# A change to a kernel

A Trainium2 kernel in raw Bass. Each change is traced through the code before it is run; then its result is given, and at the end why.

## The inputs

From the reference program:

~~~python
D_MODEL = 1024
BATCH = 1
SEQ = 128
DEPTH = 2
DEC_BATCH = 1
DEC_SEQ = 256
PAST_LEN = 128
GRID_W = 64
N_EVEN = (DEPTH + 1) // 2
N_ODD = DEPTH // 2
RMS_EPS = 1e-6
NEG_INF = -1e30
SSD_INNER = D_MODEL
SSD_HEADDIM = 64
SSD_HEADS = SSD_INNER // SSD_HEADDIM
SSD_GROUPS = 2
SSD_STATE = 128
SSD_CONV = 5
SSD_CHUNK = 128
SSD_XBC = SSD_INNER + 2 * SSD_GROUPS * SSD_STATE
HY_CH = D_MODEL
HY_ORDER = 2
HY_SHORT = 3
HY_BANDS = 16
HY_FEAT = 1 + 2 * HY_BANDS
HY_HID = 64
HY_MIN_DECAY = abs(math.log(1e-2) / 1.5)
HY_MAX_DECAY = abs(math.log(1e-2) / 0.3)
EVEN_IN = SSD_INNER + SSD_XBC + SSD_HEADS + 3 * HY_CH
EVEN_OUT = SSD_INNER + HY_CH
HEAD_DIM = 64
NA_HEADS = D_MODEL // 128
NA_WIDTH = NA_HEADS * HEAD_DIM
NA_WIN_R = 8
NA_WIN_C = 16
NA_QCB = 16
NA_KCB = NA_QCB + NA_WIN_C
MLA_HEADS = D_MODEL // 128
MLA_Q_RANK = D_MODEL // 4
MLA_KV_RANK = D_MODEL // 8
MLA_NOPE = 64
MLA_ROPE = 32
MLA_V = 64
MLA_QK = MLA_NOPE + MLA_ROPE
ROPE_FREQS = MLA_ROPE // 4
MOE_GROUPS = 4
~~~

The reference program's inputs, by name, type and shape:

~~~text
x_prompt: float32 [1, 128, 1024]
x_sample: float32 [1, 256, 1024]
state_ssd: float32 [1, 1, 2, 16, 64, 128]
cache_na_k: float32 [1, 1, 8, 128, 64]
cache_na_v: float32 [1, 1, 8, 128, 64]
cache_mla_ckv: float32 [1, 1, 128, 128]
cache_mla_krope: float32 [1, 1, 128, 32]
c: float32 [1, 1024]
c_ctx: float32 [1024]
w_ada: float32 [2, 1024, 6144]
b_ada: float32 [2, 6144]
norm_mix: float32 [2, 1024]
norm_ffn: float32 [2, 1024]
norm_final: float32 [1024]
ev_w_in: float32 [1, 1024, 5648]
ev_conv_w: float32 [1, 5, 1536]
ev_conv_b: float32 [1, 1536]
ssd_A_log: float32 [1, 2, 16]
ssd_dt_bias: float32 [1, 2, 16]
ssd_d: float32 [1, 16]
ssd_norm: float32 [1, 1024]
hy_conv_w: float32 [1, 3, 3072]
hy_conv_b: float32 [1, 3072]
hy_w1: float32 [1, 33, 64]
hy_b1: float32 [1, 64]
hy_w2: float32 [1, 64, 64]
hy_b2: float32 [1, 64]
hy_w3: float32 [1, 64, 4096]
hy_freq: float32 [1, 2, 64]
hy_bias: float32 [1, 2, 1024]
ev_w_out: float32 [1, 2048, 1024]
od_w_in: float32 [1, 1024, 1952]
mla_q_norm: float32 [1, 256]
mla_w_uq: float32 [1, 256, 768]
mla_kv_norm: float32 [1, 128]
mla_w_ukv: float32 [1, 128, 1024]
na_rel_bias: float32 [1, 8, 15, 31]
od_w_out: float32 [1, 1024, 1024]
moe_w_gr: float32 [2, 1024, 4]
moe_b_gr: float32 [2, 4]
moe_w_er: float32 [2, 1024, 32]
moe_b_er: float32 [2, 32]
moe_w_gate: float32 [2, 32, 1024, 256]
moe_w_up: float32 [2, 32, 1024, 256]
moe_w_down: float32 [2, 32, 256, 1024]
~~~

## The kernel

This version passes the check below. Parts that the changes do not touch are left out, as marked.

~~~python
from contextlib import ExitStack
import math
import numpy as np
import concourse.bass as bass
from concourse import mybir
F32 = mybir.dt.float32
I32 = mybir.dt.int32
BF16 = mybir.dt.bfloat16
ALU = mybir.AluOpType
ACT = mybir.ActivationFunctionType
AX_X = mybir.AxisListType.X
P = 128
D = 1024
KD = D // P
LP, LS = 128, 256
T = LP + LS
NT = T // P
# ... lines 18 to 26 left out
AH, AD = 8, 64
GRID_W, WIN_R, WIN_C = 64, 8, 16
ROPE = 32
QK = AD + ROPE
QR = 256
E, PERG, NG, HID = 32, 8, 4, 256
CAP = 64
AHEAD = 2
PAIRS = E // 2
ROUNDS = T // CAP
BIG = 1e30
# ... lines 38 to 43 left out
def stream_plan():
# ... lines 45 to 52 left out
    second = [("od", b) for b in (3, 0, 1, 2)] + [("odout", b) for b in range(2)]
# ... lines 54 to 63 left out
def bank_plan():
    j = []
    def job(name, by, block=None, bank=None):
        j.append((name, by, block, bank))
# ... lines 68 to 76 left out
    def scaled(which, t, early=""):
# ... lines 78 to 148 left out
    def outward(name, which, l):
        for t in range(NT):
            for h in range(2):
                job((name, t, h), "dve", (name, 3 if l == 0 else h) if t == NT - 1 else None)
# ... lines 153 to 168 stand in the diff
    outward("wout", "ffn0", 0)
    moe(0)
    for t in range(NT):
        scaled("mix1", t)
# ... lines 173 to 202 left out
PLAN = bank_plan()
JOB = {n: i for i, (n, _, _, _) in enumerate(PLAN)}
# ... lines 205 to 210 left out
def bank_order():
    at, held, banks, prior = 7, {}, [], []
    for i, (_, _, _, bank) in enumerate(PLAN):
# ... lines 214 to 226 left out
for i, tile in enumerate(ROWS):
    at = 0
# ... lines 229 to 234 left out
C_ID, C_GT, C_LE, C_LT, C_GE, C_ONE = (i * P for i in range(6))
NCST = 6 * P
def host_constants():
# ... lines 238 to 264 left out
    mask = np.where(ok, 0.0, -BIG).astype(np.float32).reshape(2, P, LS)[:, ::-1]
    nf = ROPE // 4
    inv = 10000.0 ** (-np.arange(nf) / nf)
    pos = np.stack([np.arange(LS) // GRID_W, np.arange(LS) % GRID_W])
# ... lines 269 to 279 left out
def build_kernel(nc, A, K, outs):
    with ExitStack() as ctx:
        sems = {}
        def S(name):
            if name not in sems:
                sems[name] = ctx.enter_context(nc.semaphore(name))
            return sems[name]
# ... lines 287 to 289 left out
        xR = sb("xR", [P, NT, D])
        hT = sb("hT", [P, KD, T])
# ... lines 292 to 295 left out
        rstdw = sb("rstd", [P, 512])
# ... lines 297 to 299 left out
        sgn, eps = small[:, -5:-4], small[:, -4:-3]
        counti = sb("counti", [P, 1], I32)
        ar = sb("arena", [P, 19744])
        psum = ctx.enter_context(nc.psum_tensor("bank", [P, 8, 512], F32))
# ... lines 304 to 307 left out
        ident = cst[:, C_ID:C_ID + P]
        after, upto = cst[:, C_GT:C_GT + P], cst[:, C_LE:C_LE + P]
        before, since = cst[:, C_LT:C_LT + P], cst[:, C_GE:C_GE + P]
        ones = cst[:, C_ONE:C_ONE + P]
        def area(at, *shape):
            n = int(np.prod(shape))
            assert at + n <= 19744, (at, shape)
            v = ar[:, at:at + n]
            if len(shape) == 2:
                v = v.rearrange("p (a b) -> p a b", a=shape[0])
            if len(shape) == 3:
                v = v.rearrange("p (a b c) -> p a b c", a=shape[0], b=shape[1])
            return v
        prow = area(16000, 4, P)
        d2 = area(16512, 2)
        d8 = area(16514, P)
# ... lines 324 to 330 stand in the diff
        spare = scr[:, 511:512]
        gstage = area(14336, 2, 512)
        grow = area(18432, D)
# ... lines 334 to 336 left out
        xtok = area(7680, NT, D)
# ... lines 338 to 410 left out
        oT = hT
        xs = hview[:, 0:2048].rearrange("p (b n) -> p b n", b=2)
        sg = hview[:, 2048:2560].rearrange("p (b n) -> p b n", b=2)
# ... lines 414 to 420 stand in the diff
        ahead = [area(6144 + SLOT * i, SLOT) for i in range(3)]
        yg = [area(6144 + 2048 * t, 2, D) for t in range(NT)]
        gff = area(12288, 2, D)
        gfin = area(14336, D)
        wr = area(19456, KD, NG + E)
        slotrow = scr[:, 0:T]
        rbias = scr[:, T:T + NG + E]
        rsc_g, rsc_e = rsc[:, 1000:1012], rsc[:, 1020:1023]
        efirst, thr = small[:, 0:E], small[:, E:E + ROUNDS]
        tokin, tilestart = small[:, E + ROUNDS:E + ROUNDS + 1], small[:, E + ROUNDS + 1:E + ROUNDS + 1 + NT]
        tie = small[:, E + ROUNDS + 1 + NT:E + ROUNDS + 1 + NT + PERG]
        tbli = scr[:, 512:608].bitcast(I32)
        scati = rsc[:, 1100:1196].bitcast(I32)
# ... lines 434 to 438 left out
        NORMS = ["mix0", "ffn0", "mix1", "ffn1", "final"]
        MOD_AT = {"mix0": (0, 0), "ffn0": (0, 24), "mix1": (1, 0), "ffn1": (1, 24)}
        def cols(t):
            return slice(t * P, (t + 1) * P)
        def wide(h):
            return slice(h * 512, (h + 1) * 512)
        done = S("pe_done")
        taken = {x: S(x + "_took") for x in ("act", "dve", "act_first", "dve_first")}
        def full(eng, *name):
            eng.wait_ge(done, JOB[name] + 1)
        def took(eng, *name):
            i = JOB[name]
            if TAKER[i] == "none" and name[0] == "U":
                i += 1
            if TAKER[i] != "none":
                eng.wait_ge(taken[TAKER[i]], RANK[i])
        def bank(*name):
            return banks[BANK[JOB[name]]]
# ... lines 457 to 490 left out
        def expert_full(eng, l, n, s, part):
            if s is None:
                eng.wait_ge(S("afull%d_%d" % (l, part)), 16)
            else:
                m = ring_turn(n)
                eng.wait_ge(S("efull%d_%d" % (l, 3 * s + part)), 16 * ((m - s) // 2 + 1) if isinstance(n, int) else 8 * (m - s) + 16)
# ... lines 497 to 501 left out
        def _(sp):
            for t in range(NT):
                src = A["x_prompt"][0] if t == 0 else A["x_sample"][0, (t - 1) * P:t * P, :]
                sp.dma_start(xR[:, t, :], src).then_inc(S("x_in"), 16)
            def static_load(k, first_after_experts):
                s = k % NSLOT
                if k >= NSLOT and not first_after_experts:
                    sp.wait_ge(done, LAST_USE[LOADS[k - NSLOT]] + 1)
                sp.dma_start(block_view(LOADS[k]), block_source(LOADS[k])).then_inc(S("full%d" % s), 16)
            def expert_source(l, pair, part):
                name = ("moe_w_gate", "moe_w_up", "moe_w_down")[part]
                src = A[name][l].rearrange("(q e) (p k) n -> q p e (k n)", e=2, p=P)
                return src[pair] if isinstance(pair, int) else src[bass.ds(pair, 1)].rearrange("q p e m -> (q p) e m")
# ... lines 515 to 521 stand in the diff
                    sp.wait_ge(S("cache_out"), 64)
                sp.dma_start(halves(ahead[part]), expert_source(l, AHEAD, part)).then_inc(S("afull%d_%d" % (l, part)), 16)
            def first_load(l, m, part):
                s = 3 * m + part
                last = max(k for k in range(len(FIRST) if l == 0 else len(LOADS)) if k % NSLOT == s)
                if l == 0 and s in HY_SLOTS:
                    sp.wait_ge(done, JOB[("inv", *HYO[-1], 1, 3)] + 1)
                elif l == 1 and s >= 3:
                    sp.wait_ge(done, JOB[(("vm", 3), LAST_SCORES_NA, LAST_MIXED)[s - 3]] + 1)
                else:
                    sp.wait_ge(done, LAST_USE[LOADS[last]] + 1)
                sp.dma_start(halves(expert_part(m, part)), expert_source(l, m, part)).then_inc(S("efull%d_%d" % (l, s)), 16)
            def next_load(l, n, s, pair):
                gone = ring_turn(n) - 2
                gone = gone + 1 if isinstance(n, int) and gone < AHEAD else gone + 2
                for part in range(3):
                    sp.wait_ge(S("gu_done%d" % l) if part < 2 else S("down_done%d" % l), gone)
                    sp.dma_start(halves(expert_part(s, part)), expert_source(l, pair, part)).then_inc(S("efull%d_%d" % (l, 3 * s + part)), 16)
            def expert_loads(l):
                if l == 0:
                    ahead_load(l, 0)
# ... lines 543 to 549 stand in the diff
                else:
# ... lines 551 to 560 stand in the diff
                with sp.Fori(2, r - 1) as i:
                    for b in range(2):
                        next_load(l, 2 * i + b + 1, b, (2 * i + b + 1) % PAIRS)
                next_load(l, 2 * r - 1, 0, PAIRS - 1)
                return r
            n1 = len(FIRST)
            for k in range(n1):
                if k == 1:
                    sp.wait_ge(S("rows_in"), 16 * sum(len(t) for t in ROWS))
                    sp.wait_ge(S("small_in"), 16 * 2)
                static_load(k, False)
            r = expert_loads(0)
            for k in range(n1, len(LOADS)):
                s = k % NSLOT
                gone = 2 * r - (1 if s >= 3 else 0)
                sp.wait_ge(S("down_done0") if s % 3 == 2 else S("gu_done0"), gone)
                if k >= n1 + 3:
                    sp.wait_ge(S("yg%d" % (NT - 1)), 16)
# ... lines 579 to 581 left out
        def _(pe):
            state = {"i": 0}
            def open_bank(*name):
                i = state["i"]
                assert PLAN[i][0] == name, (PLAN[i][0], name)
                state["i"] += 1
                if PRIOR[i] is not None:
                    took(pe, *PLAN[PRIOR[i]][0])
                return banks[BANK[i]]
            def mm(out, lhsT, rhs, start, stop_):
                return nc.tensor.matmul(out, lhsT, rhs, start=start, stop=stop_, skip_group_check=True)
            def tr(out, in_):
                n = in_.shape[0]
                return nc.tensor.transpose(out, in_, ident[0:n, 0:n])
# ... lines 596 to 603 left out
            def ada(l, b0):
                for b in (b0, b0 + 1):
                    ps = open_bank("adaw", l, b)
                    first = ADA_ENDS[min(e for e in ADA_ENDS if e >= (l, b))]
                    at = 22 - 2 * (b - first)
# ... lines 609 to 629 left out
            def sum_squares(which, src, n):
                ps = open_bank("ss", which)
                for k in range(n):
                    pe.wait_ge(S("sq"), sq_base(which) + k + 1)
                    last = mm(ps[:, 0:T], ones, src[:, k, :], k == 0, k == n - 1)
                last.then_inc(done, 1)
# ... lines 636 to 645 stand in the diff
                took(pe, "xn", which, t, 1)
            pe.wait_ge(S("cst_in"), 16)
            pe.wait_ge(S("rows_in"), 16 * sum(len(t) for t in ROWS))
            for i in range(4):
                ps = open_bank("par", i)
                tr(ps[:, 0:NROWS[i]], prow[0:NROWS[i], i, :]).then_inc(done, 1)
            ps = open_bank("par", 4)
            pe.wait_ge(S("d8"), 1)
            tr(ps[:, 0:KD], d8[0:KD, :]).then_inc(done, 1)
            for t in range(NT):
                scaled("mix0", t)
# ... lines 657 to 696 left out
            for t in range(NT):
# ... lines 698 to 700 left out
                mm(ps[:, 2 * HEADS:4 * HEADS], ones, dta[:, t, :, :].rearrange("p d h -> p (d h)"), True, True).then_inc(done, 1)
# ... lines 702 to 721 left out
            def decays(step, t, q):
# ... lines 723 to 725 left out
                mm(ps[:, :], before, rb.rearrange("p h l -> p (h l)"), False, True).then_inc(done, 1)
                if t:
                    ps = open_bank("cs", t, q, 0)
                    mm(ps[:, :], ones, rf.rearrange("p h l -> p (h l)"), True, True).then_inc(done, 1)
                    ps = open_bank("cs", t, q, 1)
                    mm(ps[:, :], ones, rb.rearrange("p h l -> p (h l)"), True, True).then_inc(done, 1)
# ... lines 732 to 827 left out
            def outward(name, l, n, act_at, weight):
                which = "ffn%d" % l
                for t in range(NT):
                    for h in range(2):
                        ps = open_bank(name, t, h)
                        for k in range(n):
# ... lines 834 to 836 left out
                            last = mm(ps[:, :], act_at(k)[:, cols(t)], w, k == 0, k == n - 1)
                        last.then_inc(done, 1)
                        if h == 0 and t:
# ... lines 840 to 854 stand in the diff
                    ps = open_bank("htk", l, t, h)
                    for c in range(4):
                        last = tr(ps[:, cols(c)], hT[:, h * 4 + c, cols(t)])
                    last.then_inc(done, 1)
            outward("wout", 0, 2 * KD, lambda k: szT[:, k, :] if k < KD else hyT[:, k - KD, :],
# ... lines 860 to 889 stand in the diff
                for b in range(8):
                    took(pe, *held[b])
                state["i"] += 1
# ... lines 893 to 895 left out
                def turn(n, b):
                    pe.wait_ge(S("gather%d_%d" % (l, b)), 16 * ((n - b) // 2 + 1) if isinstance(n, int) else 8 * (n - b) + 16)
                    if not (isinstance(n, int) and n == 0):
                        pe.wait_ge(s["x_act"], n)
                        pe.wait_ge(s["x_dve"], n)
                    v = xs[:, b, :].rearrange("p (m k) -> p k m", k=KD)
                    for k in range(KD):
                        last = tr(banks[k // 4][:, (k % 4) * P:(k % 4 + 1) * P], v[:, k, :])
                    last.then_inc(s["x_ps"], 1)
# ... lines 905 to 928 left out
                def down(n, b):
# ... lines 930 to 935 left out
                    w = expert_part(rs, 2).rearrange("p (e k n) -> p e k n", e=2, n=D)
                    x = hidT[:, b, :].rearrange("p (k m) -> p k m", k=2)
                    for half in range(2):
                        for k in range(2):
                            for e in range(2):
                                last = mm(banks[5 + half][e * CAP:(e + 1) * CAP, :], x[:, k, e * CAP:(e + 1) * CAP],
                                          w[:, e, k, half * 512:(half + 1) * 512], k == 0, k == 1)
                    last.then_inc(s["down_done"], 1)
                def steps(i):
# ... lines 945 to 952 stand in the diff
                turn(1, 1)
                turn_hidden(0, 0)
# ... lines 955 to 974 left out
            for c in range(8):
# ... lines 976 to 978 left out
                if c == 2:
# ... lines 980 to 982 left out
                    mm(ps[:, 0:T], ones, sqkv, True, True).then_inc(done, 1)
# ... lines 984 to 987 left out
            tr(ps[0:QK, P:2 * P], kr96).then_inc(done, 1)
# ... lines 989 to 991 left out
            tr(ps[:, P:P + QK], latT[0:QK, 3, 0:P]).then_inc(done, 1)
# ... lines 993 to 1083 left out
        def _(act):
            A_ = nc.scalar.activation
            act.dma_start(cst[:, :], K["k_cst"]).then_inc(S("cst_in"), 16)
            for i, tile in enumerate(ROWS):
                at = 0
                for name, n in tile:
# ... lines 1090 to 1096 left out
                    act.dma_start(prow[at:at + n, i, :], src).then_inc(S("rows_in"), 16)
                    at += n
            def root(which, width):
                full(act, "ss", which)
                A_(rstd, bank("ss", which)[:, 0:T], ACT.Sqrt, bias=eps[:, 0:1], scale=1.0 / width).then_inc(taken["act"], 1)
            squared = [0]
            def squares(t, h):
                A_(unread, xR[:, t, wide(h)], ACT.Square, scale=D ** -0.5, accum_out=nsum[:, t, h:h + 1]).then_inc(S("xsq"), 1)
                squared[0] += 1
                act.wait_ge(S("xsq"), squared[0])
                if h == 0:
                    A_(nsum[:, t, 0:1], nsum[:, t, 0:1], ACT.Identity, bias=eps[:, 0:1]).then_inc(S("xsq"), 1)
                    squared[0] += 1
# ... lines 1110 to 1115 stand in the diff
                act.wait_ge(S("gain"), i + 1)
                full(act, "xn", which, t, 0)
                for c in range(4):
                    last = A_(hT[:, c, cols(t)], bank("xn", which, t, 0)[:, cols(c)], ACT.Identity, scale=gmod[:, i, c, v:v + 1],
                              bias=mod[:, l, chunk0 + c, v:v + 1])
                last.then_inc(taken["act_first" if i == 0 else "act"], 1)
            def ada(l, b0):
                if (l, b0 + 1) in ADA_ENDS:
# ... lines 1124 to 1126 left out
                    A_(ada_rows, bank("adaw", l, b0 + 1)[:, :], ACT.Copy).then_inc(taken["act"], 1)
# ... lines 1128 to 1134 left out
            for i in range(4):
                full(act, "par", i)
                A_(par[:, i * P:i * P + NROWS[i]], bank("par", i)[:, 0:NROWS[i]], ACT.Copy).then_inc(taken["act"], 1)
            full(act, "par", 4)
            A_(par[:, PAR["ssd_d"]:PAR["ssd_d"] + KD], bank("par", 4)[:, 0:KD], ACT.Copy).then_inc(taken["act"], 1)
            took(act, "par", 4)
            act.wait_ge(S("const"), 1)
            conditions(0)
            act.wait_ge(S("x_in"), 16 * NT)
            A_(spare, eps[:, 0:1], ACT.Sqrt)
# ... lines 1145 to 1150 stand in the diff
            for t in range(NT):
                take_scaled("mix0", t)
            for c in range(KD):
                full(act, "z", c)
                A_(szT[:, c, :], bank("z", c)[:, 0:T], ACT.Silu).then_inc(taken["act"], 1)
# ... lines 1156 to 1162 left out
            for c in range(KX + 1):
                if c < KX:
# ... lines 1165 to 1169 left out
                    A_(cpad[:, c % 2, 2 * PAD + LP:2 * PAD + T], ps[:, LP:T], ACT.Copy).then_inc(taken["act"], 1)
# ... lines 1171 to 1175 left out
            for t in range(NT):
                for half in range(2):
                    full(act, "xtk", t, half)
                    A_(xtok[:, t, half * 512:(half + 1) * 512], bank("xtk", t, half)[:, :], ACT.Copy).then_inc(taken["act"], 1)
                full(act, "btk", t)
                A_(btok[:, t, :], bank("btk", t)[:, 0:2 * STATE], ACT.Copy).then_inc(taken["act"], 1)
            for d in range(2):
                for g in range(2):
                    full(act, "sinit", d, g)
                    A_(sent[:, 3 * d, g * 512:(g + 1) * 512], bank("sinit", d, g)[:, :], ACT.Copy).then_inc(taken["act"], 1)
            for t in range(NT):
                full(act, "wt", t)
                A_(wexp[:, t, :], bank("wt", t)[:, 0:64], ACT.Exp).then_inc(taken["act"], 1)
            for d in range(2):
                for g in range(2):
# ... lines 1191 to 1194 left out
                    A_(stout, bank("st0", d, g)[:, :].rearrange("p (c n) -> p c n", c=4), ACT.Copy).then_inc(taken["act"], 1)
# ... lines 1196 to 1201 left out
            for t in range(NT):
                for q in range(4):
# ... lines 1204 to 1206 left out
                    A_(expE.rearrange("p h l -> p (h l)"), bank("E", t, q)[:, :], ACT.Exp).then_inc(taken["act"], 1)
                    if t:
                        if step > 4:
                            full(act, "y", *divmod(step - 1, 4))
                        for d, ct in enumerate((ctf, ctb)):
                            full(act, "cs", t, q, d)
                            A_(ct.rearrange("p h l -> p (h l)"), bank("cs", t, q, d)[:, :], ACT.Exp).then_inc(taken["act"], 1)
# ... lines 1214 to 1220 left out
            for c in range(3 * KD):
# ... lines 1222 to 1228 left out
                A_(hpad[:, c % 2, 2 + LP:2 + T], ps[:, LP:T], ACT.Copy).then_inc(taken["act"], 1)
# ... lines 1230 to 1236 left out
                if (c // KD, c % KD) == GATES_AFTER:
                    for l in range(2):
                        full(act, "gr", l)
                        A_(gstage[0:KD, l, :], bank("gr", l)[0:KD, :], ACT.Copy).then_inc(taken["act"], 1)
# ... lines 1241 to 1245 left out
            for turn_, (b, o) in enumerate(HYO):
                for t in range(NT):
# ... lines 1248 to 1250 left out
                    A_(ut[:, t, :], bank("utk", b, o, t)[:, :], ACT.Copy).then_inc(taken["act"], 1)
                for s in range(2):
                    for k in range(s + 1):
# ... lines 1254 to 1256 left out
                        A_(hh[s][1][:, k, :], bank("H", b, o, s, k, 1)[:, :], ACT.Copy).then_inc(taken["act"], 1)
            def moe(l):
                which, name = "ffn%d" % l, ("wout", "odout")[l]
                for t in range(NT):
                    for h in range(2):
                        took(act, name, t, h)
                        if t == 0 and h == 0:
                            A_(spare, eps[:, 0:1], ACT.Sqrt)
# ... lines 1265 to 1273 stand in the diff
                    took(act, "htk", l, t, 1)
                    act.dma_start(rows_d[l][cols(t), :], htok[:, t, :]).then_inc(S("rows_out"), 16)
                act.wait_ge(S("gl"), l + 1)
# ... lines 1277 to 1279 left out
                A_(spare, eps[:, 0:1], ACT.Silu)
# ... lines 1281 to 1283 left out
                def take_rows(n, b):
                    act.wait_ge(s["x_ps"], n + 1)
                    A_(xsT[:, b, 0:512], banks[0][:, :], ACT.Copy).then_inc(s["x_act"], 1)
# ... lines 1287 to 1291 left out
                def take_hidden(n, b):
# ... lines 1293 to 1295 left out
                    A_(hidT[:, b, :], banks[4][:, 0:HID], ACT.Copy).then_inc(s["ht_act"], 1)
                def take_down(n, b, stored):
                    act.wait_ge(s["down_done"], n + 1)
                    act.wait_ge(S("stored%d_%d" % (l, b)), stored)
                    A_(ob[:, b, 0:512], banks[5][:, :], ACT.Copy).then_inc(s["d_act"], 1)
                take_rows(0, 0)
                take_gate(0, 0)
                take_rows(1, 1)
                take_hidden(0, 0)
                with act.Fori(0, r - 1) as i:
# ... lines 1306 to 1330 stand in the diff
                A_(latT[0:m, c, :], bank("lat", c)[0:m, 0:T], ACT.Copy).then_inc(taken["act"], 1)
            took(act, "lat", 2)
            for k in range(2):
                A_(sqq[:, k, :], latT[:, k, :], ACT.Square).then_inc(S("sq"), 1)
            A_(sqkv, latT[:, 2, :], ACT.Square).then_inc(S("sq"), 1)
            for c in range(8):
                full(act, "qk", c)
                dst = qT[:, c, :] if c < 4 else kT[:, c - 4, 0:T]
                A_(dst, bank("qk", c)[:, 0:T], ACT.Copy).then_inc(taken["act"], 1)
                if c == 2:
                    root("q", QR)
                    full(act, "ss", "kv")
                    A_(rkv, bank("ss", "kv")[:, 0:T], ACT.Sqrt, bias=eps[:, 0:1], scale=1.0 / P).then_inc(taken["act"], 1)
# ... lines 1344 to 1347 left out
            last.then_inc(taken["act"], 1)
            full(act, "ckvtok")
            A_(ckto, bank("ckvtok")[:, 0:P], ACT.Copy)
            A_(krto, bank("ckvtok")[:, P:P + QK], ACT.Copy).then_inc(taken["act"], 1)
# ... lines 1352 to 1354 left out
            for h in range(AH):
                full(act, "qm", h)
                A_(qmT[0:QK, h, :], bank("qm", h)[0:QK, 0:T], ACT.Copy).then_inc(taken["act"], 1)
                full(act, "km", h)
                A_(kmT[0:AD, h, :], bank("km", h)[0:AD, :], ACT.Copy).then_inc(taken["act"], 1)
            for t in range(4):
                full(act, "vm", t)
                A_(vm[:, t, :], bank("vm", t)[:, :], ACT.Copy).then_inc(taken["act"], 1)
            for t in range(NT):
                full(act, "v", t)
                A_(vtok[:, t, :], bank("v", t)[:, :], ACT.Copy).then_inc(taken["act"], 1)
            full(act, "ktok")
            A_(ktok, bank("ktok")[:, :], ACT.Copy).then_inc(taken["act"], 1)
            full(act, "kctx")
            A_(kT[:, :, T:T + P], bank("kctx")[:, :].rearrange("p (c n) -> p c n", c=4), ACT.Copy).then_inc(taken["act"], 1)
# ... lines 1370 to 1372 left out
            def exps(n):
                kind, i, g = TURNS[n]
                b, w = n % 3, (1 if i == "p" else 3) * P
                scale = (AD if kind == "na" else QK) ** -0.5
# ... lines 1377 to 1379 left out
                for a in range(2):
                    A_(prob[b][:, a, 0:w], bank("score", n, a)[:, 0:w], ACT.Exp, bias=nrows[:, b, 1, a:a + 1], scale=scale,
                       accum_out=nrows[:, b, 2, a:a + 1]).then_inc(taken["act"], 1)
            def take_turned(n):
# ... lines 1384 to 1387 left out
                A_(probT[n % 2][:, 0, 0:w], bank("turned", n, 0)[:, 0:w], ACT.Copy).then_inc(taken["act"], 1)
            def take_mixed(n):
# ... lines 1390 to 1392 left out
                A_(oT[:, (0 if kind == "na" else 4) + g, q0:q0 + P], bank("mixed", n)[:, 0:P], ACT.Copy).then_inc(taken["act"], 1)
# ... lines 1394 to 1401 left out
            for t in range(NT):
                dst = outs[0][0] if t == 0 else outs[1][0, (t - 1) * P:t * P, :]
                for h in range(2):
                    act.wait_ge(S("fin%d" % t), h + 1)
                    act.dma_start(dst[:, wide(h)], xR[:, t, wide(h)]).then_inc(S("y_out"), 16)
# ... lines 1407 to 1409 left out
        def _(dve):
            TT, TS, STT = nc.vector.tensor_tensor, nc.vector.tensor_scalar, nc.vector.scalar_tensor_tensor
            COPY, RED = nc.vector.tensor_copy, nc.vector.tensor_reduce
# ... lines 1413 to 1416 left out
            def take(ins):
                ins.then_inc(taken["dve"], 1)
# ... lines 1419 to 1422 left out
            def ada(l, b0):
                if (l, b0 + 1) in ADA_ENDS:
# ... lines 1425 to 1429 left out
                    take(TT(mod[:, l, 4 * first:4 * (first + n), :].rearrange("p (b m) v -> p b m v", m=4), sums,
# ... lines 1431 to 1439 left out
                    op0=add, op1=mult).then_inc(S("gain"), 1)
                dve.wait_ge(S("gain"), i + 1)
# ... lines 1442 to 1452 stand in the diff
                full(dve, "xn", which, t, 1)
                for c in range(4):
                    last = TS(hT[:, 4 + c, cols(t)], bank("xn", which, t, 1)[:, cols(c)], gmod[:, i, 4 + c, v:v + 1],
                              mod[:, l, chunk0 + 4 + c, v:v + 1], mult, add)
                last.then_inc(taken["dve_first" if i == 0 else "dve"], 1)
            def add_gated(name, l, t, h):
# ... lines 1459 to 1463 left out
                take(TT(xR[:, t, wide(h)], xR[:, t, wide(h)], ps[:, :], add))
# ... lines 1465 to 1468 left out
            COPY(d8[0:KD, :].rearrange("c (h r) -> c h r", h=2), over(d2[0:KD, :], HDIM)).then_inc(S("d8"), 1)
# ... lines 1470 to 1489 left out
            TS(dtw[:, 2, :], dtw[:, 1, :], 1.0, None, add).then_inc(S("dt_one"), 1)
# ... lines 1491 to 1544 left out
            def weigh(step, t, q):
                hs, mdec = slice(4 * q, 4 * q + 4), mdecs[step % 2]
                TT(mdec, over(cbf[:, q // 2, :], 4, False), over(dts[:, 0, t, hs], P), mult)
                link(TT(m2, over(cbb[:, q // 2, :], 4, False), over(dts[:, 1, t, hs], P), mult))
                link(TT(mdec, mdec, m2, add))
# ... lines 1550 to 1580 left out
            def filter_args(i):
# ... lines 1582 to 1593 left out
                TS(a, a, 3.1415925, -3.1415925, ALU.min, ALU.max).then_inc(S("farg"), 1)
# ... lines 1595 to 1615 left out
            TS(hsQ, hsP, sgn[:, 0:1], None, mult).then_inc(S("hs"), 1)
            dve.wait_ge(S("hypar0_in"), 16 * 5)
            dve.wait_ge(S("gates_out"), 16 * 2)
            for turn_, (b, o) in enumerate(HYO):
# ... lines 1620 to 1645 left out
                for s in range(2):
                    a0, a1 = SEGS[s]
                    for c in range(4):
                        full(dve, "inv", b, o, s, c)
                        dst = (p1T if o == 0 else hyT)[:, b * 4 + c, a0:a1]
                        take(TT(dst, dst, bank("inv", b, o, s, c)[:, 0:(s + 1) * P], mult))
            def first_of(out, values, top, n):
                v = rsc[:, 1200:1200 + NT * n].rearrange("p (t n) -> p t n", t=NT)
                m = rsc[:, 1300:1300 + NT]
                link(TT(v, values, over(top, n), ALU.is_ge))
                link(TT(v, v, over(tie[:, 0:n], NT, False), mult))
                link(RED(m, v, AX_X, ALU.max))
                link(TT(out, v, over(m, n), ALU.is_equal))
            def moe(l):
                which, name = "ffn%d" % l, ("wout", "odout")[l]
                lg = rsc[:, 0:108].rearrange("p (t n) -> p t n", t=NT)
                gl, el = lg[:, :, 0:NG], lg[:, :, NG:NG + E]
# ... lines 1663 to 1683 stand in the diff
                pr = rsc[:, 200:296].rearrange("p (t g j) -> p t g j", t=NT, g=NG)
                for t in range(NT):
                    last = TT(pr[:, t], el[:, t, :].rearrange("p (g j) -> p g j", g=NG), over(go[:, t, :], PERG), mult)
                link(last)
                es = rsc[:, 300:324].rearrange("p (t j) -> p t j", t=NT)
                o1 = rsc[:, 330:354].rearrange("p (t j) -> p t j", t=NT)
                o2 = rsc[:, 360:384].rearrange("p (t j) -> p t j", t=NT)
                e2 = rsc[:, 390:414].rearrange("p (t j) -> p t j", t=NT)
                link(RED(es, pr.rearrange("p t g j -> p t j g"), AX_X, add))
                link(RED(m1, es, AX_X, ALU.max))
# ... lines 1694 to 1704 left out
                TT(rmask, ohs[:, 0], ohs[:, 1], add).then_inc(S("chosen"), 1)
                for c in range(2):
                    STT(out=rtok[:, c, :, :, 0], in0=over(tilestart, E), scalar=float(T * c), in1=ohs[:, c], op0=add, op1=mult)
                    last = TS(rtok[:, c, :, :, 1], ohs[:, c], tokin[:, 0:1], None, mult)
                link(last)
                dve.wait_ge(S("ge"), l + 1)
                link(RED(gs_, rsc_g.rearrange("p (t g) -> p t g", t=NT), AX_X, add))
                dve.wait_ge(S("ee"), l + 1)
                link(TS(w_, rsc_e, 1.0, None, add))
                link(TT(w_, w_, gs_, mult))
                link(nc.vector.reciprocal(ysw[:, 0:NT], w_))
                link(TT(ysw[:, NT:2 * NT], ysw[:, 0:NT], rsc_e, mult))
                full(dve, "pos", l)
                pps = bank("pos", l)[:, 0:NT * E].rearrange("p (t e) -> p t e", t=NT)
# ... lines 1719 to 1753 stand in the diff
                def take_rows(n, b):
                    dve.wait_ge(s["x_ps"], n + 1)
                    COPY(xsT[:, b, 512:1024], banks[1][:, :]).then_inc(s["x_dve"], 1)
# ... lines 1757 to 1761 left out
                def take_down(n, b, stored):
                    dve.wait_ge(s["down_done"], n + 1)
                    dve.wait_ge(S("stored%d_%d" % (l, b)), stored)
                    COPY(ob[:, b, 512:1024], banks[6][:, :]).then_inc(s["d_dve"], 1)
                take_rows(0, 0)
                take_up(0, 0)
                take_rows(1, 1)
                with dve.Fori(0, r - 1) as i:
# ... lines 1770 to 1777 stand in the diff
                take_down(n, 1, 16 * (r - 1))
                def combine(t):
                    v = min(t, 1)
# ... lines 1781 to 1786 left out
                    for h in range(2):
                        TT(xR[:, t, wide(h)], xR[:, t, wide(h)], yg[t][:, 0, wide(h)], add).then_inc(S("xup"), 1)
# ... lines 1789 to 1794 left out
            def top_scores(n):
                kind, i, g = TURNS[n]
                b, w = n % 3, (1 if i == "p" else 3) * P
                scale = (AD if kind == "na" else QK) ** -0.5
# ... lines 1799 to 1804 left out
                TS(nrows[:, b, 1, :], nrows[:, b, 0, :], -scale, None, mult).then_inc(S("negm"), 1)
# ... lines 1806 to 1832 left out
            COPY(kmT[AD:QK, :, 0:T], over(latT[AD:QK, 3, :], AH, False)).then_inc(S("roped"), 1)
# ... lines 1834 to 1867 left out
        def _(pool):
# ... lines 1869 to 1914 left out
            def moe(l):
# ... lines 1916 to 1923 left out
                dma(wr[:, :, 0:NG], A["moe_w_gr"][l].rearrange("(k p) n -> p k n", p=P)).then_inc(sem, 16)
                dma(wr[:, :, NG:NG + E], A["moe_w_er"][l].rearrange("(k p) n -> p k n", p=P)).then_inc(sem, 16)
                dma(rbias[:, 0:NG], A["moe_b_gr"][l].partition_broadcast(P)).then_inc(sem, 16)
                dma(rbias[:, NG:NG + E], A["moe_b_er"][l].partition_broadcast(P)).then_inc(sem, 16)
                dma(slotrow, K["k_slots"]).then_inc(sem, 16)
# ... lines 1929 to 1935 stand in the diff
                    if not (isinstance(n, int) and n < 2):
                        pool.wait_ge(S("x_ps%d" % l), n - 1)
                    pool.wait_ge(S("table"), l + 1)
                    at = tbli[:, n:n + 1] if isinstance(n, int) else tbli[:, bass.ds(n, 1)]
                    need = pool.to_reg(n + 1)
                    nc.gpsimd.tensor_copy(idxc[:, b:b + 1], at).then_inc(S("idx%d" % l), 1)
                    pool.wait_ge(S("rows_out"), 16 * NT * (l + 1))
                    pool.wait_ge(S("idx%d" % l), need)
                    nc.gpsimd.indirect_dma_start(xs[:, b, :], None, rows_d[l], bass.IndirectOffsetOnAxis(ap=idxc[:, b:b + 1], axis=0),
                                                 bounds_check=T - 1, oob_is_err=False)\
                        .then_inc(S("gather%d_%d" % (l, b)), 16)
# ... lines 1947 to 1953 stand in the diff
                    pool.wait_ge(S("sidx%d" % l), need)
                    nc.gpsimd.indirect_dma_start(outs_d[l], bass.IndirectOffsetOnAxis(ap=idxc[:, 2 + b:3 + b], axis=0), ob[:, b, :], None,
                                                 bounds_check=2 * T - 1, oob_is_err=False)\
# ... lines 1957 to 1972 left out
                pool.wait_ge(S("table"), l + 1)
# ... lines 1974 to 2035 left out
~~~

## The check

Each version is built for the chip and then run in the instruction-level simulator with its race detector on. The run must end, and the outputs must be finite and agree with the reference within bounds. A version can fail by a data race, a semaphore race, a deadlock, NaN or inf, wrong values, a read of memory that it has not written, or a refusal by the build. The simulator fills memory that was never written with NaN and refuses most reads of bytes that still belong to an earlier tile.

## Change 1, to the kernel above

~~~diff
--- before.py
+++ after.py
@@ -153,16 +153,20 @@
                 if h == 0 and t:
                     scaled(which, t - 1)
                     if t == 2:
-                        job(("rt", l, 0), "dve")
-        job(("rt", l, 1), "dve")
+                        job(("rt", l, 0), "act")
+        job(("lg", l, 0), "dve")
+        job(("rt", l, 1), "act")
         scaled(which, 2)
+        job(("lg", l, 1), "dve")
     def moe(l):
-        for t in range(2):
+        def by_token(t):
             for h in range(2):
                 job(("htk", l, t, h), "act")
-        job(("rt", l, 2), "dve")
-        for h in range(2):
-            job(("htk", l, 2, h), "act")
+        by_token(0)
+        job(("rt", l, 2), "act")
+        by_token(1)
+        job(("lg", l, 2), "dve")
+        by_token(2)
         job(("pos", l), "dve")
         job(("tbl", l), "dve")
         job(("MOE", l), "none")
@@ -324,7 +328,8 @@
         conds = (area(18944, KD, 54), area(13848, KD, 54))
         pick = scr[:, 512:536]
         ada_rows = rstdw[:, :]
-        diag = (rstdw[:, 0:P], rstdw[:, P:2 * P])
+        lgT = (rstdw[:, 0:P], rstdw[:, P:2 * P])
+        xn = {w: area(8192 if w == "mix0" else 14336, NT, D) for w in ("mix0", "ffn0", "mix1", "ffn1")}
         unread = rstdw[:, 2 * P:4 * P].bitcast(BF16)
         nsum = scr[:, 618:624].rearrange("p (t h) -> p t h", t=NT)
         nrs = small[:, -3:]
@@ -414,7 +419,7 @@
         hid = hview[:, 2560:3072].rearrange("p (b n) -> p b n", b=2)
         xsT, hidT, ob = area(0, 2, D), area(2048, 2, HID), area(2560, 2, D)
         htok = area(0, NT, D)
-        onehot = area(3072, NT, T // 2).bitcast(BF16)
+        onehots = [area(at, NT, T // 2).bitcast(BF16) for at in (3072, 3968)]
         rmask = area(3648, NT, E)
         rtok = area(3744, 2, NT * E).bitcast(BF16).rearrange("p c (t e x) -> p c t e x", t=NT, x=2)
         rsc = area(4608, 1500)
@@ -515,7 +520,9 @@
             def halves(dst):
                 return dst.rearrange("p (e m) -> p e m", e=2)
             def ahead_load(l, part):
-                if l == 0:
+                if part == 2:
+                    sp.wait_ge(done, JOB[("xn", "ffn%d" % l, NT - 1, 1)] + 1)
+                elif l == 0:
                     sp.wait_ge(done, JOB[("utk", *HYO[-1], NT - 1) if part == 0 else ("inv", *HYO[-1], 1, 3)] + 1)
                 else:
                     sp.wait_ge(done, JOB[LAST_MIXED] + 1)
@@ -543,7 +550,6 @@
                     first_load(l, 1, 0)
                     first_load(l, 1, 1)
                     ahead_load(l, 1)
-                    ahead_load(l, 2)
                     for part in range(3):
                         first_load(l, 0, part)
                     first_load(l, 1, 2)
@@ -551,10 +557,11 @@
                     first_load(l, 0, 0)
                     for part in range(3):
                         first_load(l, 1, part)
-                    for part in range(3):
+                    for part in range(2):
                         ahead_load(l, part)
                     for part in (1, 2):
                         first_load(l, 0, part)
+                ahead_load(l, 2)
                 for n in range(AHEAD + 1, AHEAD + 3):
                     next_load(l, n, ring_turn(n) % 2, n)
                 r = trips(sp, l)
@@ -636,10 +643,9 @@
             def scaled(which, t):
                 for h in range(2):
                     ps = open_bank("xn", which, t, h)
-                    if h == 0:
-                        pe.wait_ge(S("diag"), NT * NORMS.index(which) + t + 1)
+                    pe.wait_ge(S("xn%d" % h), NT * NORMS.index(which) + t + 1)
                     for c in range(4):
-                        last = mm(ps[:, cols(c)], xR[:, t, cols(4 * h + c)], diag[t % 2], True, True)
+                        last = tr(ps[:, cols(c)], xn[which][:, t, cols(4 * h + c)])
                     last.then_inc(done, 1)
             def mixer_input(which, t=NT - 1):
                 took(pe, "xn", which, t, 0)
@@ -840,15 +846,21 @@
                             scaled(which, t - 1)
                             if t == 2:
                                 router(l, 0)
+                logits(l, 0)
                 router(l, 1)
                 scaled(which, 2)
+                logits(l, 1)
             def router(l, t):
                 ps = open_bank("rt", l, t)
                 pe.wait_ge(S("router_in%d" % l), 16 * 5)
                 mixer_input("ffn%d" % l, t)
                 for k in range(KD):
-                    last = mm(ps[:, 0:NG + E], hT[:, k, cols(t)], wr[:, k, :], k == 0, k == KD - 1)
+                    last = mm(ps[0:NG + E, 0:P], wr[:, k, :], hT[:, k, cols(t)], k == 0, k == KD - 1)
                 last.then_inc(done, 1)
+            def logits(l, t):
+                ps = open_bank("lg", l, t)
+                took(pe, "rt", l, t)
+                tr(ps[:, 0:NG + E], lgT[t % 2][0:NG + E, :]).then_inc(done, 1)
             def by_token(l, t):
                 mixer_input("ffn%d" % l, t)
                 for h in range(2):
@@ -860,30 +872,26 @@
                     lambda k, h: (k // 4, block_view(("wout", k // 4))[:, k % 4, wide(h)]))
             def moe(l):
                 by_token(l, 0)
+                router(l, 2)
                 by_token(l, 1)
-                router(l, 2)
+                logits(l, 2)
                 by_token(l, 2)
                 ps = open_bank("pos", l)
                 pe.wait_ge(S("chosen"), l + 1)
-                for t in range(NT):
-                    for u in range(t):
-                        mm(ps[:, t * E:(t + 1) * E], ones, rmask[:, u, :], u == 0, False)
-                    mm(ps[:, t * E:(t + 1) * E], before, rmask[:, t, :], t == 0, True)
-                for t in range(NT):
-                    last = mm(ps[:, NT * E:(NT + 1) * E], ones, rmask[:, t, :], t == 0, t == NT - 1)
-                last.then_inc(done, 1)
+                mask = rmask.rearrange("p t e -> p (t e)")
+                mm(ps[:, 0:NT * E], before, mask, True, False)
+                mm(ps[:, NT * E:(NT + 1) * E], ones, mask[:, 0:E], True, False)
+                mm(ps[:, E:(NT + 1) * E], ones, mask, False, False)
+                mm(ps[:, 2 * E:(NT + 1) * E], ones, mask[:, 0:2 * E], False, True).then_inc(done, 1)
                 ps = open_bank("tbl", l)
                 for c in range(2):
                     pe.wait_ge(S("onehot"), 2 * l + c + 1)
                     for r in range(ROUNDS):
                         for par_ in range(2):
                             for t in range(NT):
-                                at = 2 * PAIRS * (c * ROUNDS + r)
-                                o = ps[par_ * CAP:(par_ + 1) * CAP, at:at + 2 * PAIRS]
+                                o = ps[par_ * CAP:(par_ + 1) * CAP, 2 * PAIRS * r:2 * PAIRS * (r + 1)]
                                 rhs = rtok[:, c, t, :, :].rearrange("p (q e) x -> p e q x", e=2)[:, par_, :, :]
-                                last = mm(o, onehot[:, t, r * CAP:(r + 1) * CAP], rhs, t == 0, t == NT - 1)
-                    if c == 0:
-                        last.then_inc(S("tbl0"), 1)
+                                last = mm(o, onehots[c][:, t, r * CAP:(r + 1) * CAP], rhs, c == 0 and t == 0, c == 1 and t == NT - 1)
                 last.then_inc(done, 1)
                 assert PLAN[state["i"]][0] == ("MOE", l)
                 held = {BANK[j]: PLAN[j][0] for j in range(state["i"])}
@@ -945,8 +953,8 @@
                     for b in range(2):
                         n = 2 * i + 1 + b
                         gate_up(n, 1 - b)
+                        turn(n + 1, b)
                         down(n - 1, b)
-                        turn(n + 1, b)
                         turn_hidden(n, 1 - b)
                 turn(0, 0)
                 gate_up(0, 0)
@@ -1110,6 +1118,12 @@
                 else:
                     act.wait_ge(S("xsq"), squared[0])
                     A_(nrs[:, t:t + 1], nsum[:, t, 0:1], ACT.Sqrt, bias=nsum[:, t, 1:2]).then_inc(S("xrt"), 1)
+            def scale(which, t):
+                act.wait_ge(S("xrs"), NT * NORMS.index(which) + t + 1)
+                A_(xn[which][:, t, 0:512], xR[:, t, 0:512], ACT.Copy, scale=nrs[:, t:t + 1]).then_inc(S("xn0"), 1)
+            def take_logits(l, t):
+                full(act, "rt", l, t)
+                A_(lgT[t % 2][0:NG + E, :], bank("rt", l, t)[0:NG + E, 0:P], ACT.Copy).then_inc(taken["act"], 1)
             def take_scaled(which, t):
                 l, chunk0 = MOD_AT[which]
                 i, v = NORMS.index(which), min(t, 1)
@@ -1145,6 +1159,9 @@
             for t in range(NT):
                 for h in range(2):
                     squares(t, h)
+                if t:
+                    scale("mix0", t - 1)
+            scale("mix0", NT - 1)
             for b in (0, 2):
                 ada(0, b)
             took(act, "ada", 0, 3)
@@ -1265,9 +1282,15 @@
                         squares(t, h)
                         if h == 0 and t:
                             take_scaled(which, t - 1)
+                            if t == 2:
+                                take_logits(l, 0)
+                    scale(which, t)
+                take_logits(l, 1)
                 take_scaled(which, NT - 1)
                 A_(spare, eps[:, 0:1], ACT.Exp)
                 for t in range(NT):
+                    if t == 1:
+                        take_logits(l, 2)
                     for h in range(2):
                         full(act, "htk", l, t, h)
                         A_(htok[:, t, wide(h)], bank("htk", l, t, h)[:, :], ACT.Copy).then_inc(taken["act"], 1)
@@ -1306,25 +1329,37 @@
                     for b in range(2):
                         n = 2 * i + 1 + b
                         take_gate(n, 1 - b)
+                        take_rows(n + 1, b)
                         take_down(n - 1, b, 16 * i)
-                        take_rows(n + 1, b)
                         take_hidden(n, 1 - b)
                 n = 2 * r - 1
                 take_gate(n, 1)
                 take_down(n - 1, 0, 16 * (r - 1))
                 take_hidden(n, 1)
                 take_down(n, 1, 16 * (r - 1))
-                for t in range(NT):
+                A_(spare, eps[:, 0:1], ACT.Sqrt)
+                def weigh(t):
                     act.wait_ge(S("yg%d" % t), 16 * (l + 1))
                     A_(yg[t][:, 0, :], yg[t][:, 0, :], ACT.Copy, scale=ysw[:, t:t + 1]).then_inc(S("y0"), 1)
-                A_(spare, eps[:, 0:1], ACT.Sqrt)
-                for t in range(NT):
+                def measure(t):
                     for h in range(2):
                         act.wait_ge(S("xup"), 2 * NT * l + 2 * t + h + 1)
                         squares(t, h)
+                weigh(0)
+                weigh(1)
+                measure(0)
+                weigh(2)
+                if l == 0:
+                    scale("mix1", 0)
+                measure(1)
+                if l == 0:
+                    scale("mix1", 1)
+                    take_scaled("mix1", 0)
+                measure(2)
             moe(0)
-            for t in range(NT):
-                take_scaled("mix1", t)
+            scale("mix1", 2)
+            take_scaled("mix1", 1)
+            take_scaled("mix1", 2)
             for c in range(4):
                 m = QK if c == 3 else P
                 full(act, "lat", c)
@@ -1442,11 +1477,10 @@
             def root(which, t):
                 i = NORMS.index(which)
                 dve.wait_ge(S("xrt"), NT * i + t + 1)
-                link(nc.vector.reciprocal(nrs[:, t:t + 1], nrs[:, t:t + 1]))
+                nc.vector.reciprocal(nrs[:, t:t + 1], nrs[:, t:t + 1]).then_inc(S("xrs"), 1)
+                dve.wait_ge(S("xrs"), NT * i + t + 1)
                 if which != "final":
-                    if t >= 2:
-                        full(dve, "xn", which, t - 2, 1)
-                    TS(diag[t % 2], ident, nrs[:, t:t + 1], None, mult).then_inc(S("diag"), 1)
+                    TS(xn[which][:, t, 512:D], xR[:, t, 512:D], nrs[:, t:t + 1], None, mult).then_inc(S("xn1"), 1)
             def take_scaled(which, t):
                 l, chunk0 = MOD_AT[which]
                 i, v = NORMS.index(which), min(t, 1)
@@ -1663,21 +1697,21 @@
                 go = rsc[:, 120:132].rearrange("p (t g) -> p t g", t=NT)
                 gm_, gs_, m1, m2_, w_ = (rsc[:, 140 + 4 * i:140 + 4 * i + NT] for i in range(5))
                 def take_logits(t):
-                    full(dve, "rt", l, t)
+                    full(dve, "lg", l, t)
                     dve.wait_ge(S("router_in%d" % l), 16 * 5)
-                    take(TT(lg[:, t, :], bank("rt", l, t)[:, 0:NG + E], rbias, add))
+                    take(TT(lg[:, t, :], bank("lg", l, t)[:, 0:NG + E], rbias, add))
                 for t in range(NT):
                     add_gated(name, l, t, 0)
                     if t:
                         take_scaled(which, t - 1)
-                        if t == 2:
-                            take_logits(0)
                     add_gated(name, l, t, 1)
+                    if t == 2:
+                        take_logits(0)
                     root(which, t)
+                take_scaled(which, 2)
                 take_logits(1)
-                take_scaled(which, 2)
                 take_logits(2)
-                took(dve, "rt", l, 2)
+                took(dve, "lg", l, 2)
                 link(RED(gm_, gl, AX_X, ALU.max))
                 TT(rsc_g.rearrange("p (t g) -> p t g", t=NT), gl, over(gm_, NG), sub).then_inc(S("gl"), 1)
                 first_of(go, gl, gm_, NG)
@@ -1719,35 +1753,29 @@
                 pp = rsc[:, 620:812].rearrange("p (c t e) -> p c t e", c=2, t=NT)
                 posn = rsc[:, 820:826]
                 cm, cmp_ = rsc[:, 860:861], rsc[:, 862:868]
-                link(RED(cm, bank("pos", l)[:, NT * E:(NT + 1) * E], AX_X, ALU.max))
+                RED(cm, bank("pos", l)[:, NT * E:(NT + 1) * E], AX_X, ALU.max)
                 for c in range(2):
                     last = TT(pp[:, c], pps, ohs[:, c], mult)
                 take(last)
                 took(dve, "pos", l)
+                link(RED(posn.rearrange("p (c t) -> p c t", c=2), pp, AX_X, add))
+                for c in range(2):
+                    for t in range(NT):
+                        last = TS(onehots[c][:, t, :], slotrow, posn[:, c * NT + t:c * NT + t + 1], None, ALU.is_equal)
+                    last.then_inc(S("onehot"), 1)
                 link(TS(cmp_, thr, cm, float(PAIRS // 2), ALU.is_lt, mult))
                 link(RED(cm, cmp_[:, 1:ROUNDS], AX_X, add))
                 COPY(counti[:, :], cm).then_inc(S("trips%d" % l), 1)
-                link(RED(posn.rearrange("p (c t) -> p c t", c=2), pp, AX_X, add))
-                for c in range(2):
-                    if c:
-                        dve.wait_ge(S("tbl0"), l + 1)
-                    for t in range(NT):
-                        last = TS(onehot[:, t, :], slotrow, posn[:, c * NT + t:c * NT + t + 1], None, ALU.is_equal)
-                    last.then_inc(S("onehot"), 1)
                 full(dve, "tbl", l)
-                tb, tb2 = rsc[:, 900:996], rsc[:, 1400:1496]
-                tps = bank("tbl", l)[:, 0:384].rearrange("p (c r x) -> p c r x", c=2, x=2)
-                link(RED(tb, tps[:, 0], AX_X, add))
-                take(RED(tb2, tps[:, 1], AX_X, add))
+                tb, sf = rsc[:, 900:996], rsc[:, 1300:1396]
+                empty, second = rsc[:, 1200:1296], rsc[:, 1400:1496]
+                take(RED(tb, bank("tbl", l)[:, 0:192].rearrange("p (r x) -> p r x", x=2), AX_X, add))
                 took(dve, "tbl", l)
-                link(TT(tb, tb, tb2, add))
-                empty, sf = rsc[:, 1200:1296], rsc[:, 1300:1396]
-                link(TS(empty, tb, 0.0, 4096.0, ALU.is_equal, mult))
+                TS(empty, tb, 0.0, 4096.0, ALU.is_equal, mult)
+                link(TS(second, tb, float(T + 1), -float(T), ALU.is_ge, mult))
                 link(STT(out=sf, in0=tb, scalar=-1.0, in1=empty, op0=add, op1=add))
-                COPY(scati, sf)
-                link(TS(empty, tb, float(T + 1), -float(T), ALU.is_ge, mult))
-                link(TT(sf, sf, empty, add))
-                COPY(tbli, sf).then_inc(S("table"), 1)
+                TT(tbli, sf, second, add).then_inc(S("table"), 1)
+                COPY(scati, sf).then_inc(S("stores"), 1)
                 r = trips(dve, l)
                 s = {x: S("%s%d" % (x, l)) for x in
                      ("x_ps", "x_act", "x_dve", "gu_done", "silu", "hid", "ht_done", "ht_act", "down_done", "d_act", "d_dve")}
@@ -1770,8 +1798,8 @@
                     for b in range(2):
                         n = 2 * i + 1 + b
                         take_up(n, 1 - b)
+                        take_rows(n + 1, b)
                         take_down(n - 1, b, 16 * i)
-                        take_rows(n + 1, b)
                 n = 2 * r - 1
                 take_up(n, 1)
                 take_down(n - 1, 0, 16 * (r - 1))
@@ -1929,7 +1957,6 @@
                 took(pool, ("wout", "odout")[l], 0, 1)
                 gate_row(1)
                 full(pool, "htk", l, NT - 1, 1)
-                pool.wait_ge(S("table"), l + 1)
                 nc.gpsimd.memset(xs, 0.0).then_inc(S("xs0"), 1)
                 pool.wait_ge(S("xs0"), l + 1)
                 def gather(n, b):
@@ -1947,7 +1974,7 @@
                 def scatter(n, b):
                     for who in ("d_act", "d_dve"):
                         pool.wait_ge(S("%s%d" % (who, l)), n + 1)
-                    pool.wait_ge(S("table"), l + 1)
+                    pool.wait_ge(S("stores"), l + 1)
                     need = pool.to_reg(n + 1)
                     nc.gpsimd.tensor_copy(idxc[:, 2 + b:3 + b], scati[:, bass.ds(n, 1)]).then_inc(S("sidx%d" % l), 1)
                     pool.wait_ge(S("rows_out"), 16 * NT * (l + 1))
~~~

### Trace

1. Hunks, in order.
- Bank plan: "rt" moves from dve to act; new "lg" jobs by dve; "htk" order regrouped by `by_token`.
- `diag` goes; `lgT` is `rstdw` columns 0:128 and 128:256; `xn` takes 3072 columns at 8192 (mix0) or 14336.
- `onehots` has two copies, at 3072 and 3968.
- `ahead_load` part 2 waits for the last "xn" job and is issued later.
- `scaled` becomes a transpose of `xn`; the router output is transposed; `logits` transposes it back.
- "pos" becomes four matmuls; "tbl" accumulates both choices into one set of 192 columns.
- PE, ACT and DVE swap turn/take_rows with down/take_down.
- ACT gets `scale`, `take_logits` and an interleaved weigh/measure; DVE `root` writes `xn`.
- DVE reorders the table arithmetic and adds `stores`; Pool drops one `table` wait and changes another.

2. Does the bank plan match the issue order? In `outward`, rt0 comes at t=2 after scaled(1), then lg0, rt1, scaled 2, lg1. PE prints the same sequence. In `moe`, the plan is htk0, rt2, htk1, lg2, htk2, and PE prints by_token(0), router(2), by_token(1), logits(2), by_token(2). ACT takes rt0 after take_scaled(1), then rt1, xn2, htk0, rt2, htk1, htk2. DVE takes xn1 and lg0, then xn2, lg1, lg2. Each consumer follows the job order.

3. Can lgT[0] be overwritten by t=2 before logits(0) has read it? ACT's take_logits(2) waits for rt 2, and PE completes matmuls in program order with lg0 ahead of rt2. That closes it. The router shape is lhsT `wr[:, k, :]` (128x36) and rhs 128x128, giving 36x128. `tr` of [36,128] uses `ident[0:36,0:36]` and gives 128x36. All are legal fp32 operands.

4. Who writes xn before PE reads it? ACT writes columns 0:512 and increments `xn0`; DVE writes 512:1024 and increments `xn1`. PE waits for `NT * NORMS.index(which) + t + 1` on `xn%d` for its half h. For mix1, t=0 that is 7, after three increments each for mix0 and ffn0. ACT's scale reads `nrs` after `xrs`, which the reciprocal increments, and DVE's own scalar read waits for `xrs` too. The read is ordered.

5. Does xn at 14336..17408 meet `ahead[2]`? That load waits for job ("xn", ffn, 2, 1), the last reader, and PE order covers the earlier ones. `onehots` occupy 3072..3648 and 3968..4544: T//2 = 192, times 3 = 576. `rmask` is 3648..3744, `rtok` is 3744..3936, and `rsc` starts at 4608. There is no overlap.

6. Four pos matmuls share one bank. The first is `mm(ps[:, 0:NT * E], before, mask, True, False)`, columns 0..95. The second is `mm(ps[:, NT * E:(NT + 1) * E], ones, mask[:, 0:E], True, False)`, columns 96..127, and it also has start True. The Trainium skill's PSUM page says a first_mm matmul clears the bits of the whole 2 KiB bank on the quadrants it writes, data untouched. After the second matmul only columns 96..127 have the bit set. The third, `mm(ps[:, E:(NT + 1) * E], ones, mask, False, False)`, therefore overwrites columns 32..95 and adds on 96..127. Columns 32..63 hold ones@mask0 without before@mask1. Columns 64..95 hold mask1, and the fourth matmul adds mask0; before@mask2 is missing.
The total in 96..127 is mask0+mask2+mask1, which is right, so the trip count stays right.

7. Did the old form have the same exposure? For t=1 the old code started with u=0 and then added `before`; for t=2 it ran u=0, u=1, before. Every group finished before the next start, so no bits were lost mid-group. The new order is different in kind.

8. The tbl bank: `c == 0 and t == 0` gives start for each (r, par_). Trip c=0, r=0, par 0 writes partitions 0..63, columns 0..31. At r=1 the start on the same quadrants clears the bits of columns 0..31; r=5 clears those of 128..159. When c=1 comes, r=0, t=0 has start False on a clear bit, so it overwrites. Choice 0's entries are lost for r=0..4; only r=5 keeps both. par 1 does the same in quadrants 2 and 3. The old code held the choices in separate columns with t==0 starting each group.

9. What follows? In tiles 1 and 2 all tokens of one expert get one position, and most choice-0 slots read zero. `empty` becomes 4096 there, so `scati` exceeds `bounds_check=2 * T - 1` and the scatter writes nothing. Summed entries point at other rows or out of bounds. Rows of `outs_d[l]` for choice 0 (0..383) are mostly never written. `yg` is fetched from those results; its DMA lines are left out, as is any initialisation of `outs_d`. If there is none, the fetch reads NaN.

10. Expert loop: turn(n+1,b) now precedes down(n-1,b). ACT and DVE take rows first as well, so x_act and x_dve agree. Would Pool's order deadlock? turn(n+1) needs gather(n+1), whose only wait on another engine's progress in the expert loop is x_ps n. If Pool scattered n-1 before gathering n+1, a cycle would form; Pool's loop is left out, so this stays open.

11. Scatter waits for `stores`, incremented after `scati`; gather keeps its own `table` wait. The zeroing of `xs` without `table` still follows htk and the hT readers printed before it: xs lies over hT, and PE order puts rt2 and the last xn before htk(2,1), for which Pool waits. This is ordered.

12. `RED(cm, ...)` is unlinked, but DVE is FIFO and `took(dve, "pos", l)` waits on a later instruction before cm is read. `TT(tbli, sf, second, add)` mixes fp32 inputs with an int32 output, which the engine converts; integers here are small.

13. Ranking: steps 6 and 8 are certain on every schedule, given bank-wide clearing of bits. They leave the dispatch table wrong and most result rows unwritten, so NaN from unwritten scratch rows is expected ahead of a finite mismatch. Were `outs_d` initialised, the failure would be finite wrong values. Pool's hidden loop order is a lesser risk. The forecast is non-finite data.

Verdict before the run: it produces NaN or inf (chance of passing: 27 in 100).

### Result

The version produced NaN or inf.

~~~text
NonfiniteError: expert_rows0 has 131072 nan elements, 50%
~~~

## Trying a fix

Steps 6, 8 and 9 found it. 131072 NaN elements are 128 rows of 1024, likely choice 0 of one 262144-element `yg` fetch from `expert_rows0`. The repair must keep one start per bank and quadrant, in both "pos" and "tbl".

~~~diff
--- before.py
+++ after.py
@@ -881,5 +881,5 @@
                 mask = rmask.rearrange("p t e -> p (t e)")
                 mm(ps[:, 0:NT * E], before, mask, True, False)
-                mm(ps[:, NT * E:(NT + 1) * E], ones, mask[:, 0:E], True, False)
+                mm(ps[:, NT * E:(NT + 1) * E], ones, mask[:, 0:E], False, False)
                 mm(ps[:, E:(NT + 1) * E], ones, mask, False, False)
                 mm(ps[:, 2 * E:(NT + 1) * E], ones, mask[:, 0:2 * E], False, True).then_inc(done, 1)
@@ -892,5 +892,5 @@
                                 o = ps[par_ * CAP:(par_ + 1) * CAP, 2 * PAIRS * r:2 * PAIRS * (r + 1)]
                                 rhs = rtok[:, c, t, :, :].rearrange("p (q e) x -> p e q x", e=2)[:, par_, :, :]
-                                last = mm(o, onehots[c][:, t, r * CAP:(r + 1) * CAP], rhs, c == 0 and t == 0, c == 1 and t == NT - 1)
+                                last = mm(o, onehots[c][:, t, r * CAP:(r + 1) * CAP], rhs, c == 0 and r == 0 and t == 0, c == 1 and t == NT - 1)
                 last.then_inc(done, 1)
                 assert PLAN[state["i"]][0] == ("MOE", l)
~~~

The first "pos" matmul clears all four quadrants, so columns 96..127 are overwritten once and then added to. In "tbl" each `par_` clears its own two quadrants at r 0, later columns overwrite on clear bits, and choice 1 adds. Every result row should then be stored. The remaining risk lies behind the old stop: the interleaved `mix1` scaling, the reuse of 14336 and the second layer, with Pool's loop unseen. Passing is more likely than not. Chance of passing: 80 in 100.

The patched version passed the check.

The run confirms the two flags together, with no NaN and no later fault behind it; neither hunk ran alone, and the patched version was not run on a chip. The patch cures the fault and gives up nothing of the change. "The repair must keep one start per bank and quadrant" is too strict: a start between finished sums is harmless, as in the old code.

## Why change 1 failed

The Trainium skill's PSUM page says a start clears the written bits of the whole bank on the quadrants it writes and keeps the data, so the next matmul without a start overwrites there. The old code finished each group in its own columns before the next start. A chip follows the same rule and would return wrong rows, with stale scratch in place of NaN.

The trace in hindsight. The forecast was right. Step 8 decided the NaN. Step 6 found a second fault of the same rule, but it leaves tile 0's positions intact, so alone it does not explain a missing choice-0 half of tile 0. The message does not name the tile, and the fetch lines are left out; that tile 0 was fetched first is likely.

One detail in step 9 is false: "Summed entries point at other rows or out of bounds". For r = 0 to 4 only choice-1 entries survive, each at least T + 1 = 385 by the code's own threshold. Two sum to at least 770, less 1 is 769, above 767, so they only fall out of bounds. The faulty positions are at most 256, so r = 5, whose slots start at 320 if the left-out `k_slots` counts up from 0, takes no token.

Step 9 also rested on left-out lines for the initialisation of `outs_d`; the NaN shows that unwritten rows had none. Step 10 left Pool's loop order open; the pass of the patched version shows that no deadlock arose there in the simulator. Step 11's claim that `xs` lies over hT rests on a left-out view.

To carry over. When matmul groups sharing a PSUM bank are merged or reordered so that one accumulates again after another has started, list every start per bank and quadrant and check that none falls between two matmuls of an unfinished sum.
